# Quartered first-layer loads of the memory and its projection weights, and a final layer norm spread over the Vector, Scalar and GpSimd engines with half-row output stores

A Trainium2 kernel in raw Bass, reviewed for correctness before it was run.

## The reference

~~~python
import jax, jax.numpy as jnp
from jax import lax
import numpy as np
D_MODEL = 1024
BATCH = 1
SEQ = 256
DEPTH = 2
MEM_LEN = 256
HEAD_DIM = 64
POOL_WINDOWS = (2, 4, 8, 16)
POOL_WIDTH = D_MODEL // 4
POOL_GROUP = POOL_WIDTH // len(POOL_WINDOWS)
DSA_HEADS = 8
DSA_WIDTH = DSA_HEADS * HEAD_DIM
DSA_PATTERNS = ((128, 1), (512, 4), (2048, 16))
DSA_BLOCK = 128
MEM_HEADS = 4
MEM_WIDTH = MEM_HEADS * HEAD_DIM
MIX_WIDTH = POOL_WIDTH + DSA_WIDTH + MEM_WIDTH
IN_WIDTH = POOL_WIDTH + 3 * DSA_WIDTH + MEM_WIDTH
SPLITS = (POOL_WIDTH, POOL_WIDTH + DSA_WIDTH, POOL_WIDTH + 2 * DSA_WIDTH, POOL_WIDTH + 3 * DSA_WIDTH)
ROPE_THETA = 500000.0
ROT_DIM = HEAD_DIM // 4
N_EXPERTS = 64
TOP_K = 8
N_GROUPS = 8
TOPK_GROUPS = 4
D_EXPERT = 256
D_SHARED = 256
ROUTED_SCALE = 2.5
MOE_BLOCK = 128
LN_EPS = 1e-5
DEEPNORM_ALPHA = (2 * DEPTH) ** 0.25
DEEPNORM_BETA = (8 * DEPTH) ** -0.25
kernel_name = "hybrid_pool_dilated_mem_moe_deepnorm"
F32 = jnp.float32
def layer_norm(x, g, b):
    xf = x.astype(F32)
    mu = xf.mean(-1, keepdims=True)
    var = jnp.square(xf - mu).mean(-1, keepdims=True)
    return ((xf - mu) * lax.rsqrt(var + LN_EPS) * g.astype(F32) + b.astype(F32)).astype(x.dtype)
def rope_tables(S):
    pos = jnp.arange(S, dtype=F32)
    inv = ROPE_THETA ** (-jnp.arange(0, ROT_DIM, 2, dtype=F32) / ROT_DIM)
    ang = pos[:, None] * inv[None, :]
    return jnp.cos(ang), jnp.sin(ang)
def partial_rotary(x, cos, sin):
    half = ROT_DIM // 2
    xr = x[..., :ROT_DIM].astype(F32)
    x1, x2 = xr[..., :half], xr[..., half:]
    c, s = cos[None, :, None, :], sin[None, :, None, :]
    rot = jnp.concatenate([x1 * c - x2 * s, x2 * c + x1 * s], axis=-1).astype(x.dtype)
    return jnp.concatenate([rot, x[..., ROT_DIM:]], axis=-1)
def multiscale_pool(u, w_pool, pool_scale):
    B, S, _ = u.shape
    grp = u.astype(F32).reshape(B, S, len(POOL_WINDOWS), POOL_GROUP)
    csum = jnp.cumsum(grp, axis=1)
    t = jnp.arange(S)
    outs = []
    for g, w in enumerate(POOL_WINDOWS):
        cg = csum[:, :, g]
        lag = jnp.pad(cg, ((0, 0), (w, 0), (0, 0)))[:, :S]
        cnt = jnp.minimum(t + 1, w).astype(F32)[None, :, None]
        outs.append((cg - lag) / cnt - grp[:, :, g])
    pooled = jnp.stack(outs, axis=2).astype(u.dtype)
    mixed = jnp.einsum('bsgc,gcd->bsgd', pooled, w_pool)
    return mixed.reshape(B, S, POOL_WIDTH) * pool_scale
def dilated_window_branch(q, k, v, dilation, lookback):
    B, S, H, Dh = q.shape
    L = S // dilation
    nb = -(-L // DSA_BLOCK)
    Lp = nb * DSA_BLOCK
    def split(a):
        a = a.reshape(B, L, dilation, H, Dh)
        return jnp.pad(a, ((0, 0), (0, Lp - L), (0, 0), (0, 0), (0, 0)))
    def band(a):
        a = jnp.pad(split(a), ((0, 0), (DSA_BLOCK, 0), (0, 0), (0, 0), (0, 0)))
        a = a.reshape(B, nb + 1, DSA_BLOCK, dilation, H, Dh)
        return jnp.concatenate([a[:, :-1], a[:, 1:]], axis=2)
    qs = split(q).reshape(B, nb, DSA_BLOCK, dilation, H, Dh).astype(F32)
    kb, vb = band(k).astype(F32), band(v).astype(F32)
    s = jnp.einsum('bnqrhd,bnkrhd->bnrhqk', qs, kb) * (Dh ** -0.5)
    qi = jnp.arange(DSA_BLOCK)[:, None]
    kj = jnp.arange(2 * DSA_BLOCK)[None, :]
    diff = qi + DSA_BLOCK - kj
    key_row = (jnp.arange(nb)[:, None, None] - 1) * DSA_BLOCK + kj[None]
    valid = ((diff >= 0) & (diff <= lookback))[None] & (key_row >= 0)
    s = jnp.where(valid[None, :, None, None], s, -jnp.inf)
    m = s.max(-1, keepdims=True)
    p = jnp.exp(s - m)
    den = p.sum(-1, keepdims=True)
    o = jnp.einsum('bnrhqk,bnkrhd->bnqrhd', p / den, vb)
    lse = (m + jnp.log(den))[..., 0]
    o = o.reshape(B, Lp, dilation, H, Dh)[:, :L].reshape(B, S, H, Dh)
    lse = lse.transpose(0, 1, 4, 2, 3).reshape(B, Lp, dilation, H)[:, :L].reshape(B, S, H)
    return o, lse
def dilated_attention(q, k, v):
    outs, lses = [], []
    for window, dilation in DSA_PATTERNS:
        o, lse = dilated_window_branch(q, k, v, dilation, window // dilation)
        outs.append(o)
        lses.append(lse)
    wts = jax.nn.softmax(jnp.stack(lses, axis=0), axis=0)
    return jnp.einsum('pbsh,pbshd->bshd', wts, jnp.stack(outs, axis=0))
def memory_attention(q, k, v):
    s = jnp.einsum('bshd,bmhd->bhsm', q.astype(F32), k.astype(F32)) * (HEAD_DIM ** -0.5)
    p = jax.nn.softmax(s, axis=-1)
    return jnp.einsum('bhsm,bmhd->bshd', p, v.astype(F32))
def hybrid_mixer(x, mem, w_in, w_pool, pool_scale, w_mem_kv, w_out, cos, sin):
    B, S, _ = x.shape
    h = x @ w_in
    u, q, k, v, qm = jnp.split(h, list(SPLITS), axis=-1)
    heads = lambda a: a.reshape(a.shape[0], a.shape[1], -1, HEAD_DIM)
    q = partial_rotary(heads(q), cos, sin)
    k = partial_rotary(heads(k), cos, sin)
    y_pool = multiscale_pool(u, w_pool, pool_scale)
    y_dsa = dilated_attention(q, k, heads(v)).astype(x.dtype).reshape(B, S, DSA_WIDTH)
    km, vm = jnp.split(mem @ w_mem_kv, 2, axis=-1)
    y_mem = memory_attention(heads(qm), heads(km), heads(vm)).astype(x.dtype).reshape(B, S, MEM_WIDTH)
    return jnp.concatenate([y_pool, y_dsa, y_mem], axis=-1) @ w_out
def swiglu(x, wg, wu, wd):
    return (jax.nn.silu(x @ wg) * (x @ wu)) @ wd
def route(xf, w_router, router_bias):
    N = xf.shape[0]
    scores = jax.nn.sigmoid((xf @ w_router).astype(F32))
    biased = scores + router_bias.astype(F32)
    grp_score = lax.top_k(biased.reshape(N, N_GROUPS, -1), 2)[0].sum(-1)
    _, grp_idx = lax.top_k(grp_score, TOPK_GROUPS)
    grp_mask = jax.nn.one_hot(grp_idx, N_GROUPS, dtype=F32).sum(-2) > 0
    expert_mask = jnp.repeat(grp_mask, N_EXPERTS // N_GROUPS, axis=-1)
    _, top_idx = lax.top_k(jnp.where(expert_mask, biased, -jnp.inf), TOP_K)
    top_w = jnp.take_along_axis(scores, top_idx, axis=-1)
    top_w = top_w / top_w.sum(-1, keepdims=True) * ROUTED_SCALE
    return top_idx, top_w
def routed_experts(xf, top_idx, top_w, w_gate, w_up, w_down):
    N, D = xf.shape
    A = N * TOP_K
    e_flat = top_idx.reshape(A)
    tok_flat = jnp.repeat(jnp.arange(N, dtype=jnp.int32), TOP_K)
    order = jnp.argsort(e_flat)
    e_sorted, tok_sorted = e_flat[order], tok_flat[order]
    w_sorted = top_w.reshape(A)[order]
    counts = jnp.bincount(e_flat, length=N_EXPERTS)
    padded = (counts + MOE_BLOCK - 1) // MOE_BLOCK * MOE_BLOCK
    pend = jnp.cumsum(padded)
    pstart = pend - padded
    start = jnp.cumsum(counts) - counts
    dest = pstart[e_sorted] + jnp.arange(A) - start[e_sorted]
    n_blocks = -(-A // MOE_BLOCK) + N_EXPERTS
    rows_tok = jnp.zeros((n_blocks * MOE_BLOCK,), jnp.int32).at[dest].set(tok_sorted)
    block_e = jnp.minimum(jnp.searchsorted(pend, jnp.arange(n_blocks) * MOE_BLOCK, side='right'), N_EXPERTS - 1)
    xb = xf[rows_tok].reshape(n_blocks, MOE_BLOCK, D)
    def expert_block(args):
        xblk, e = args
        return swiglu(xblk, w_gate[e], w_up[e], w_down[e])
    yb = lax.map(expert_block, (xb, block_e)).reshape(n_blocks * MOE_BLOCK, D)
    contrib = yb[dest] * w_sorted[:, None].astype(yb.dtype)
    return jax.ops.segment_sum(contrib, tok_sorted, num_segments=N)
def moe_ffn(x, w_router, router_bias, w_gate, w_up, w_down, ws_gate, ws_up, ws_down):
    B, S, D = x.shape
    xf = x.reshape(B * S, D)
    top_idx, top_w = route(xf, w_router, router_bias)
    y = routed_experts(xf, top_idx, top_w, w_gate, w_up, w_down) + swiglu(xf, ws_gate, ws_up, ws_down)
    return y.reshape(B, S, D)
def setup_inputs(seed: int = 0) -> dict:
    key = jax.random.key(seed)
    ks = jax.random.split(key, 20)
    nrm = lambda k, shape, scale: jax.random.normal(k, shape, F32) * scale
    L, D, E = DEPTH, D_MODEL, N_EXPERTS
    return {
        "x": nrm(ks[0], (BATCH, SEQ, D), 1.0),
        "mem": nrm(ks[1], (BATCH, MEM_LEN, D), 1.0),
        "w_in": nrm(ks[2], (L, D, IN_WIDTH), D ** -0.5),
        "w_pool": nrm(ks[3], (L, len(POOL_WINDOWS), POOL_GROUP, POOL_GROUP), POOL_GROUP ** -0.5),
        "pool_scale": 1.0 + nrm(ks[4], (L, POOL_WIDTH), 0.1),
        "w_mem_kv": nrm(ks[5], (L, D, 2 * MEM_WIDTH), D ** -0.5),
        "w_out": nrm(ks[6], (L, MIX_WIDTH, D), MIX_WIDTH ** -0.5 * DEEPNORM_BETA),
        "ln1_g": 1.0 + nrm(ks[7], (L, D), 0.02),
        "ln1_b": nrm(ks[8], (L, D), 0.02),
        "w_router": nrm(ks[9], (L, D, E), D ** -0.5),
        "router_bias": nrm(ks[10], (L, E), 0.01),
        "w_gate": nrm(ks[11], (L, E, D, D_EXPERT), D ** -0.5),
        "w_up": nrm(ks[12], (L, E, D, D_EXPERT), D ** -0.5),
        "w_down": nrm(ks[13], (L, E, D_EXPERT, D), D_EXPERT ** -0.5 * DEEPNORM_BETA),
        "ws_gate": nrm(ks[14], (L, D, D_SHARED), D ** -0.5),
        "ws_up": nrm(ks[15], (L, D, D_SHARED), D ** -0.5),
        "ws_down": nrm(ks[16], (L, D_SHARED, D), D_SHARED ** -0.5 * DEEPNORM_BETA),
        "ln2_g": 1.0 + nrm(ks[17], (L, D), 0.02),
        "ln2_b": nrm(ks[18], (L, D), 0.02),
    }
def reference(x, mem, w_in, w_pool, pool_scale, w_mem_kv, w_out, ln1_g, ln1_b, w_router, router_bias,
              w_gate, w_up, w_down, ws_gate, ws_up, ws_down, ln2_g, ln2_b):
    cos, sin = rope_tables(x.shape[1])
    for l in range(DEPTH):
        mix = hybrid_mixer(x, mem, w_in[l], w_pool[l], pool_scale[l], w_mem_kv[l], w_out[l], cos, sin)
        x = layer_norm(DEEPNORM_ALPHA * x + mix, ln1_g[l], ln1_b[l])
        ffn = moe_ffn(x, w_router[l], router_bias[l], w_gate[l], w_up[l], w_down[l],
                      ws_gate[l], ws_up[l], ws_down[l])
        x = layer_norm(DEEPNORM_ALPHA * x + ffn, ln2_g[l], ln2_b[l])
    return x
_drawn_inputs = setup_inputs
def setup_inputs(seed=0):
    import zlib
    import numpy as np
    out = dict(_drawn_inputs(seed))
    spreads = {}
    factors = {}
    for name, (base, spread) in spreads.items():
        noise = np.random.default_rng([zlib.crc32(name.encode()), seed]).standard_normal(out[name].shape)
        drawn = base * np.exp(spread * noise) if base else spread * noise
        out[name] = __import__('jax').numpy.asarray(drawn.astype(out[name].dtype))
    for name, factor in factors.items():
        out[name] = (out[name] * factor).astype(out[name].dtype)
    return out
~~~

## The kernel before

This version passed the check below.

Parts that the change does not touch are left out, as marked.

~~~python
from contextlib import ExitStack
import numpy as np
import concourse.bass as bass
from concourse import mybir
F32 = mybir.dt.float32
BF16 = mybir.dt.bfloat16
I32 = mybir.dt.int32
ALU = mybir.AluOpType
ACT = mybir.ActivationFunctionType
AX = mybir.AxisListType
P = 128
DEPTH, D, S = 2, 1024, 256
NT = S // P
KD = D // P
HD = 64
DSA_HEADS, MEM_HEADS = 8, 4
SCALE = HD ** -0.5
WINDOWS = (2, 4, 8, 16)
PATTERNS = ((128, 1), (512, 4), (2048, 16))
ROT = HD // 4
POOL_W = D // 4
E, TOPK, GROUPS, TOP_GROUPS = 64, 8, 8, 4
F = 256
KF = F // P
SLOTS = 32
PAIRS = E // 2
SMALL_W = KD * E + E + 2 * HD + 2
SCRATCH = 9920
BLOCKS = PAIRS // 2
USES = [len(range(g, PAIRS, 3)) for g in range(3)]
ROUNDS = P // SLOTS
ROUTED_SCALE = 2.5
ALPHA = float((2 * DEPTH) ** 0.25)
EPS = 1e-5
BIG = 1e30
GONE = -3e38
CONSTS = {}
# ... lines 38 to 42 left out
NCONST = _at
# ... lines 44 to 77 left out
ROTATE = list(range(32))
ROTATE[0:ROT] = [d + ROT // 2 for d in range(ROT // 2)] + list(range(ROT // 2))
HEAD_PAIRS = (DSA_HEADS + MEM_HEADS) // 2
DSA_PAIRS = DSA_HEADS // 2
# ... lines 82 to 94 left out
BANK_OF, ORDER = {}, {}
# ... lines 96 to 101 left out
CHUNKS = ["kv", "q", "k", "v", "uqm", "wo0", "wo1", "sgu", "sd"]
LAST_USE = ["vm", "raw1", "raw3", "v1", "qm", "wo2", "wo3", "sh1", "acc3"]
W_CHUNK = KD * 512
def build(nc, x, xt, memt, dense, shared_dn, small_w, ln1_g, ln1_b, w_gu, w_dn, ln2_g, ln2_b,
          consts, before_ones, pool_mat, out):
    with ExitStack() as ctx:
        def sb(name, shape, dt=F32):
            return ctx.enter_context(nc.sbuf_tensor(name, shape, dt))
        def sem(name):
            return ctx.enter_context(nc.semaphore(name))
        bank = [ctx.enter_context(nc.psum_tensor(f"bank{i}", [P, 512], F32)) for i in range(8)]
        acc = bank[0:4]
        G, H, Y = bank[4], bank[5], bank[6:8]
# ... lines 115 to 181 left out
        GU = [slots[:, i, 0:2 * W_CHUNK].rearrange("p (e j k n) -> p e j k n", e=2, j=2, k=KD) for i in range(3)]
        DN = [slots[:, i, 2 * W_CHUNK:].rearrange("p (e k n) -> p e k n", e=2, k=KF) for i in range(3)]
        region = [slots[:, 2, i * W_CHUNK:(i + 1) * W_CHUNK] for i in range(3)]
        W = [r.rearrange("p (k n) -> p k n", k=KD) for r in region]
# ... lines 186 to 200 left out
        mv = small[:, 32:36].rearrange("p (t n) -> p t n", t=NT)
        rstd = small[:, 36:38]
        stats = small[:, 38:62].rearrange("p (t h n) -> p t h n", t=NT, h=2)
        wsum = small[:, 62:64]
# ... lines 205 to 216 left out
        pool_in = sem("pool_in")
        ln_in = sem("ln_in")
        chunk_in = [[sem(f"chunk_in{i}_{h}") for h in range(2)] for i in range(3)]
        memt_in = [sem(f"memt_in{h}") for h in range(2)]
        xt_in = sem("xt_in")
        x_ready = sem("x_ready")
        qk_sb = sem("qk_sb")
        negm_rd = sem("negm_rd")
        exp_rd = sem("exp_rd")
        p_rd = sem("p_rd")
        var_rd = sem("var_rd")
        varp_rd = sem("varp_rd")
        rstd_rd = sem("rstd_rd")
        power_set = sem("power_set")
        chosen_rd = sem("chosen_rd")
        route_rd = sem("route_rd")
        w3_rd = sem("w3_rd")
        split_hi = sem("split_hi")
        split_rs = sem("split_rs")
        split_rd = sem("split_rd")
        ssilu = sem("ssilu")
        dve_link = sem("dve_link")
        out_done = sem("out_done")
        class Pass:
            def __init__(self, tag):
                self.sel_rd = sem(f"{tag}_sel_rd")
                self.g_full = sem(f"{tag}_g_full")
                self.g_sb = sem(f"{tag}_g_sb")
                self.selT_ps = sem(f"{tag}_selT_ps")
                self.selT_sb = sem(f"{tag}_selT_sb")
                self.h_full = sem(f"{tag}_h_full")
                self.silu_rd = sem(f"{tag}_silu_rd")
                self.h_rd = sem(f"{tag}_h_rd")
                self.hT_ps = sem(f"{tag}_hT_ps")
                self.hT_sb = sem(f"{tag}_hT_sb")
                self.y_full = sem(f"{tag}_y_full")
                self.hi_rd = sem(f"{tag}_hi_rd")
                self.res_rd = sem(f"{tag}_res_rd")
                self.mid_rd = sem(f"{tag}_mid_rd")
                self.lo_rd = sem(f"{tag}_lo_rd")
                self.comb = sem(f"{tag}_comb")
                self.w_in = [[sem(f"{tag}_{w}_in{b}") for b in range(3)] for w in ("gu", "dn")]
                self.pos_rd = sem(f"{tag}_pos_rd")
        main = Pass("main")
        more = [Pass(f"more{l}") for l in range(DEPTH)]
        block = ctx.enter_context(nc.Block())
        def stand_alone(eng):
            eng.sem_inc(carried, 1)
        def x_at(l, i, t):
            return x_ready, 4 * l + 2 * i + t + 2
        def x_before(l):
# ... lines 268 to 274 left out
        def pairs_of_pass(base, body, start=0, ahead=None):
            for q in range(start, PAIRS):
                body(base + q, q, q % 3, q % 2, q // 3, q == 0, q == PAIRS - 1)
                if q == PAIRS // 2 and ahead is not None:
                    ahead()
        count_in = {}
# ... lines 281 to 307 left out
        def _(sp):
            def chunk(l, c):
# ... lines 310 to 313 left out
                if name == "sd":
                    sp.dma_start(region[r][:, 0:KF * D], shared_dn[l]).then_inc(chunk_in[r][0], 16)
                    sp.sem_inc(chunk_in[r][1], 16)
                else:
                    for h in range(2):
                        a, z = h * W_CHUNK // 2, (h + 1) * W_CHUNK // 2
                        sp.dma_start(region[r][:, a:z], dense[l, c][:, a:z]).then_inc(chunk_in[r][h], 16)
            def load_gu(ps, l, q, g):
                sp.dma_start(slots[:, g, 0:2 * W_CHUNK], w_gu[l * PAIRS + q]).then_inc(ps.w_in[0][g], 16)
            def load_dn(ps, l, q, g):
                sp.dma_start(slots[:, g, 2 * W_CHUNK:], w_dn[l * PAIRS + q]).then_inc(ps.w_in[1][g], 16)
            def norms(l, g_, b_):
                sp.dma_start(lng, g_.rearrange("l (o d) -> l o d", o=1)[l].to_broadcast([P, D])).then_inc(ln_in, 16)
                sp.dma_start(lnb, b_.rearrange("l (o d) -> l o d", o=1)[l].to_broadcast([P, D])).then_inc(ln_in, 16)
            def run(ps, l, turn, round_):
                base = turn * PAIRS
                if round_ is not None:
                    for q in range(3):
                        load_gu(ps, l, q, q)
                        load_dn(ps, l, q, q)
                def body(n, q, g, b, use, first, last):
                    sp.wait_ge(ps.h_full, n - 2)
                    load_gu(ps, l, q, g)
                    sp.wait_ge(ps.y_full, 2 * (n - 2))
                    load_dn(ps, l, q, g)
                pairs_of_pass(base, body, 3, (lambda: load_count(sp, l)) if round_ is None else None)
                if round_ is not None:
                    sp.wait_ge(ps.comb, base + PAIRS)
                    stand_alone(sp)
            for l in range(DEPTH):
                last = (l - 1) * PAIRS + PAIRS - 3
                if l:
                    sp.wait_ge(main.h_full, last + 1)
                mt = memT[l].rearrange("p k s -> p (k s)")
                r = region[0]
                for h in range(2):
                    a, z = h * KD * S // 2, (h + 1) * KD * S // 2
                    sp.dma_start(mt[:, a:z], memt[:, a:z]).then_inc(memt_in[h], 16)
                    a, z = h * W_CHUNK // 2, (h + 1) * W_CHUNK // 2
                    sp.dma_start(r[:, a:z], dense[l, 0][:, a:z]).then_inc(chunk_in[0][h], 16)
                if l == 0:
                    sp.dma_start(xT[:].rearrange("p k s -> p (k s)"), xt).then_inc(xt_in, 16)
                chunk(l, 1)
                if l == 0:
                    sp.dma_start(cst[:], consts).then_inc(const_in, 16)
                    sp.dma_start(bo[:], before_ones).then_inc(const_in, 16)
                else:
                    sp.wait_ge(main.y_full, 2 * last + 2)
                chunk(l, 2)
                if l:
                    sp.wait_ge(main.y_full, 2 * (l * PAIRS - 1))
                load_gu(main, l, 0, 0)
                load_dn(main, l, 0, 0)
                if l == 0:
                    sp.dma_start(xs[:], x[0].rearrange("(t p) d -> p t d", p=P)).then_inc(x_in, 16)
                else:
                    sp.wait_ge(*x_before(l))
                sp.dma_start(sw[:], small_w[l]).then_inc(small_in, 16)
                sp.dma_start(r8[:], pool_mat).then_inc(pool_in, 16)
                chunk(l, 3)
                for c in range(4, 6):
                    chunk(l, c)
                load_gu(main, l, 1, 1)
                load_dn(main, l, 1, 1)
                chunk(l, 6)
                chunk(l, 7)
                sp.wait_ge(*full_at(l, "pooled"))
                norms(l, ln1_g, ln1_b)
                chunk(l, 8)
                sp.wait_ge(*x_at(l, 0, NT - 1))
                norms(l, ln2_g, ln2_b)
                sp.wait_ge(*full_at(l, "sh1"))
                load_gu(main, l, 2, 2)
                sp.wait_ge(*full_at(l, "acc3"))
                load_dn(main, l, 2, 2)
                run(main, l, l, None)
                with sp.If(count_in[sp.engine, l] > SLOTS):
                    rounds(sp, l, run)
                    sp.nop()
                with sp.Else():
                    sp.nop()
            for t in range(NT):
                sp.wait_ge(*x_at(DEPTH - 1, 1, t))
                sp.dma_start(out[0, t * P:(t + 1) * P, :], xs[:, t, :]).then_inc(out_done, 16)
            sp.wait_ge(out_done, 16 * NT)
        @block.tensor
        def _(pe):
            def fill(l, name):
                pe.wait_ge(*free_at(l, name))
                return bank[BANK_OF[name]]
            def filled(l, name, ins):
                ins.then_inc(full[BANK_OF[name]], 1)
            def chunk_wait(l, c, halves=(0, 1)):
                for h in halves:
                    pe.wait_ge(chunk_in[c % 3][h], 48 * l + 16 * (c // 3) + 16)
            def gather(ps, B, quarter, buf, to=G):
                for kk in range(2):
                    k = 2 * quarter + kk
                    for t in range(NT):
                        for s in range(3):
                            m = pe.matmul(to[:].rearrange("p (k x t c) -> p k x t c", k=2, x=4, t=NT)[:, kk, :, t, :],
                                          xsp[:, t, s, k::KD], sel[:, buf, t, :].rearrange("p (x c) -> p x c", x=4),
                                          start=s == 0, stop=s == 2)
                m.then_inc(ps.g_full, 1)
            def turn_sel(ps, q):
                if ps is not main:
                    stand_alone(pe)
                gb = G[:].bitcast(BF16)
                half = sel[:, q // 2 % 2, :, 64 * (q % 2):64 * (q % 2) + 64]
                for t in range(NT):
                    pe.transpose(gb[64 * t:64 * t + 64, 0:P], half[:, t, :], identb[:])
                for t in range(NT):
                    wq = w3[:, t].rearrange("p (r e) s -> p r (e s)", e=2)
                    m = pe.matmul(G[64 * t:64 * t + 64, 256:262], half[:, t, :], wq[:, q, :],
                                  start=True, stop=True)
                m.then_inc(ps.selT_ps, 1)
# ... lines 430 to 458 left out
            def run(ps, l, turn, round_):
# ... lines 460 to 469 left out
                def body(n, q, g, b, use, first, last):
# ... lines 471 to 504 left out
                                for a in range(2):
                                    r0 = 64 * t + 32 * a
                                    m = pe.matmul(Y[half][r0:r0 + 32, :], hT[:, kc * P + 64 * a + 32 * t:kc * P + 64 * a + 32 * t + 32],
                                                  DN[g][:, a, kc, half * 512:(half + 1) * 512],
                                                  start=kc == 0, stop=kc == KF - 1)
                        m.then_inc(ps.y_full, 1)
                    if not last:
                        if filling:
                            pe.wait_ge(ps.g_sb, fills + 2)
                        else:
                            pe.wait_ge(ps.selT_sb, n + 1)
                        turn_sel(ps, q + 1)
                pairs_of_pass(base, body, 0, (lambda: load_count(pe, l)) if round_ is None else None)
                combine(ps, base + PAIRS - 1, 1)
            within = ExitStack()
            more_rounds(pe, run)
            for l in range(DEPTH):
                begin(pe, l, within)
                o = fill(l, "kmT")
                for j in range(2):
                    for k in range(KD):
                        if j == 0 and k % 4 == 0:
                            chunk_wait(l, 0, (k // 4,))
                            pe.wait_ge(memt_in[k // 4], 16 * l + 16)
                        m = pe.matmul(o[:, j * S:(j + 1) * S], W[0][:, k, j * P:(j + 1) * P], memT[l][:, k, :],
                                      start=k == 0, stop=k == KD - 1)
                filled(l, "kmT", m)
                o = fill(l, "vm")
                for t in range(2):
                    for k in range(KD):
                        m = pe.matmul(o[:, t * 256:(t + 1) * 256], memT[l][:, k, t * P:(t + 1) * P], W[0][:, k, 256:512],
                                      start=k == 0, stop=k == KD - 1)
                filled(l, "vm", m)
                if l == 0:
                    pe.wait_ge(xt_in, 16)
                else:
                    for t in range(NT):
                        pe.wait_ge(x_ready, 4 * l + t)
                        for j in range(2):
                            name = f"xTa{2 * t + j}"
                            o = fill(l, name)
                            for kk in range(4):
                                m = pe.transpose(o[:, kk * P:(kk + 1) * P], xs[:, t, 4 * j + kk::KD], ident)
                            filled(l, name, m)
                    for g in range(4):
                        pe.wait_ge(*read_at(l, f"xTa{g}"))
                for i in range(4):
                    c = 1 + i // 2
                    o = fill(l, f"raw{i}")
                    for j in range(2):
                        for k in range(KD):
                            if i % 2 == 0 and j == 0 and k % 4 == 0:
                                chunk_wait(l, c, (k // 4,))
                            m = pe.matmul(o[:, j * S:(j + 1) * S], W[c][:, k, (2 * (i % 2) + j) * P:(2 * (i % 2) + j + 1) * P],
# ... lines 559 to 607 left out
                def project(i, ks):
# ... lines 609 to 614 left out
                    for k in ks:
                        pe.wait_ge(*read_at(l, "pmix" if k < 2 else f"o{k - 2}"))
                        first = not any(j == i for j, _ in begun)
                        begun.add((i, k))
# ... lines 619 to 712 left out
                def turn_tile(t):
                    pe.wait_ge(*x_at(l, 0, t))
                    for j in range(2):
                        name = f"xTb{2 * t + j}"
# ... lines 717 to 760 left out
        @block.scalar
        def _(act):
            def copy(out_, in_, **kw):
                return act.activation(out_, in_, ACT.Copy, **kw)
            def take(l, name):
                act.wait_ge(*full_at(l, name))
                return bank[BANK_OF[name]]
            def evac(l, name, dst):
                copy(dst, take(l, name)[:, :]).then_inc(read[BANK_OF[name]], 1)
            def run(ps, l, turn, round_):
                base = turn * PAIRS
                first_fill = turn * 4 * BLOCKS
                def g_quarter(B, quarter, src=G):
                    act.wait_ge(ps.g_full, first_fill + 4 * B + quarter + 1)
                    dst = xg[B % 2][:, 2 * quarter:2 * quarter + 2].rearrange("p k r e s -> p (k r e s)")
                    copy(dst, src[:, :]).then_inc(ps.g_sb, 1)
                for f in range(4):
                    g_quarter(0, f, bank[4 + f])
                def body(n, q, g, b, use, first, last):
                    act.wait_ge(ps.h_full, n + 1)
                    act.activation(sg[:, 0, :], H[:, 0:F], ACT.Silu).then_inc(ps.silu_rd, 1)
                    if q // 2 + 1 < BLOCKS:
                        for f in range(2):
                            g_quarter(q // 2 + 1, 2 * (q % 2) + f)
                    act.wait_ge(ps.selT_sb, n + 1)
                    for half in range(2):
                        act.wait_ge(ps.y_full, 2 * n + half + 1)
                        copy(ysp[:, 0, half * 512:(half + 1) * 512], Y[half][:, :], scale=wslot[:, b:b + 1])\
                            .then_inc(ps.hi_rd, 1)
                    for half in range(2):
                        act.wait_ge(ps.res_rd, 2 * n + half + 1)
                        copy(ysp[:, 1, half * 512:(half + 1) * 512], yres[:, half * 512:(half + 1) * 512])\
                            .then_inc(ps.mid_rd, 1)
# ... lines 794 to 798 left out
            for l in range(DEPTH):
                begin(act, l, within)
                if l == 0:
                    act.wait_ge(power_set, 1)
                prepare(ACT.Exp)
                evac(l, "kmT", kmT.rearrange("p k s -> p (k s)"))
# ... lines 805 to 810 left out
                for i in range(4):
                    if i >= 2:
                        act.wait_ge(qk_sb, 4 * l + i - 1)
                    evac(l, f"raw{i}", raw[:, i % 2, :])
                def exps(c):
                    i = c % 2
                    for h in range(2):
                        u = 2 * c + h
                        act.wait_ge(negm_rd, 2 * HEAD_PAIRS * l + u + 1)
                        for t in range(NT):
                            if c < DSA_PAIRS:
# ... lines 822 to 826 left out
                            m = act.activation(prob_of(c)[:, h, a:z], src, ACT.Exp, bias=negm[i][:, 2 * h + t:2 * h + t + 1],
                                               scale=SCALE, accum_out=den[i][:, 2 * h + t:2 * h + t + 1])
                        m.then_inc(*((exp_rd, 1) if c < DSA_PAIRS else (read[BANK_OF[f"s{u}"]], 1)))
                def turned(c):
                    w = 3 * P if c < DSA_PAIRS else 4 * P
                    if c:
                        act.wait_ge(*full_at(l, f"o{c - 1}"))
                    for h in range(2):
                        name = f"pT{2 * c + h}"
                        s_ = take(l, name)
                        copy(pT[:, h, 0:w], s_[:, 0:w]).then_inc(read[BANK_OF[name]], 1)
                def heads_out(c):
                    name = f"o{c}"
                    copy(mixT[:, 2 + c, :], take(l, name)[:, 0:S]).then_inc(read[BANK_OF[name]], 1)
                exps(0)
                evac(l, "v0", vv[:, 0, :])
# ... lines 843 to 862 left out
                def split(t, part):
                    if part == 0:
                        act.wait_ge(*x_at(l, 0, t))
                        copy(xsp[:, t, 0, :], xs[:, t, :]).then_inc(split_hi, 1)
                    else:
                        act.wait_ge(split_rs, 2 * l + t + 1)
                        copy(xsp[:, t, 1, :], xres[:, t, :]).then_inc(split_hi, 1)
                def turned_tile(t):
                    for j in range(2):
                        name = f"xTb{2 * t + j}"
                        copy(xT[:, 4 * j:4 * j + 4, t * P:(t + 1) * P],
                             take(l, name)[:, :].rearrange("p (k s) -> p k s", k=4)).then_inc(read[BANK_OF[name]], 1)
                def exp_logits(t):
                    name = f"logit{t}"
                    act.activation(sig[:, t * E:(t + 1) * E], take(l, name)[:, 0:E], ACT.Exp, scale=-1.0)\
                        .then_inc(read[BANK_OF[name]], 1)
                def shared_silu(t):
                    act.wait_ge(*full_at(l, f"sh{t}"))
                    act.activation(sg[:, t, :], bank[BANK_OF[f"sh{t}"]][:, 0:F], ACT.Silu).then_inc(ssilu, 1)
                turned_tile(0)
                split(0, 0)
                exp_logits(0)
                turned_tile(1)
                split(1, 0)
                exp_logits(1)
                prepare(ACT.Silu)
                split(0, 1)
                shared_silu(0)
                shared_silu(1)
                evac(l, "shT", hT)
                split(1, 1)
                run(main, l, l, None)
                branch(act, l, within)
        @block.vector
        def _(dve):
            dve.memset(small[:], 0.0)
            dve.memset(power[:], -0.5).then_inc(power_set, 1)
            for s_ in [*read, x_ready]:
                dve.sem_inc(s_, 1)
            dve.wait_ge(const_in, 32)
            dve.tensor_copy(identb[:], ident).then_inc(setup_done, 1)
            links = [0]
            def link(ins):
                links[0] += 1
                ins.then_inc(dve_link, 1)
                dve.wait_ge(dve_link, links[0])
            def take(l, name):
                dve.wait_ge(*full_at(l, name))
                return bank[BANK_OF[name]]
            def evac(l, name, dst):
                dve.tensor_copy(dst, take(l, name)[:, :]).then_inc(read[BANK_OF[name]], 1)
            def residual_stats(l, i, t, names):
                for h in range(2):
                    v = xs[:, t, h * 512:(h + 1) * 512]
                    dve.scalar_tensor_tensor(v, v, ALPHA, take(l, names[h])[:, :], ALU.mult, ALU.add)\
                        .then_inc(read[BANK_OF[names[h]]], 1)
                for h in range(2):
                    dve.wait_ge(*read_at(l, names[h]))
                    m = dve.bn_stats(stats[:, t, h, :], xs[:, t, h * 512:(h + 1) * 512])
                link(m)
                dve.bn_aggr(mv[:, t, :], stats[:, t, :, :]).then_inc(var_rd, 1)
            def normalised(l, i, t):
                dve.wait_ge(rstd_rd, 4 * l + 2 * i + t + 1)
                dve.wait_ge(ln_in, 64 * l + 32 * i + 32)
                v = xs[:, t, :]
                link(dve.scalar_tensor_tensor(v, v, mv[:, t, 0:1], lng, ALU.subtract, ALU.mult))
                dve.scalar_tensor_tensor(v, v, rstd[:, t:t + 1], lnb, ALU.mult, ALU.add).then_inc(x_ready, 1)
            def split_residual(l, t):
                dve.wait_ge(split_hi, 4 * l + t + 1)
                dve.tensor_tensor(xres[:, t, :], xs[:, t, :], xsp[:, t, 0, :], ALU.subtract).then_inc(split_rs, 1)
            def split_last(l, t):
                dve.wait_ge(split_hi, 4 * l + 2 + t + 1)
                dve.tensor_tensor(xsp[:, t, 2, :], xres[:, t, :], xsp[:, t, 1, :], ALU.subtract).then_inc(split_rd, 1)
            def weights(l, t):
                def tile(v, n=E):
# ... lines 938 to 952 left out
            def run(ps, l, turn, round_):
                base = turn * PAIRS
                if round_ is not None:
                    dve.tensor_scalar(pos, pos, -float(SLOTS), None, ALU.add).then_inc(ps.pos_rd, 1)
                    dve.wait_ge(ps.pos_rd, round_ + 1)
                slots = cc("slot").unsqueeze(1).to_broadcast([P, 4, SLOTS])
# ... lines 959 to 982 left out
                def body(n, q, g, b, use, first, last):
                    if q % 2 == 0 and q // 2 + 1 < BLOCKS:
                        if not first:
                            dve.wait_ge(ps.selT_ps, n)
                        build_sel(q // 2 + 1)
                    dve.wait_ge(ps.silu_rd, n + 1)
                    dve.tensor_tensor(hh[:, 0, :], sg[:, 0, :], H[:, F:2 * F], ALU.mult).then_inc(ps.h_rd, 1)
                    dve.wait_ge(ps.hT_ps, n + 1)
                    dve.tensor_copy(hT[:, 0:F], H[:, 0:F]).then_inc(ps.hT_sb, 1)
                    dve.wait_ge(ps.selT_sb, n + 1)
                    if not first:
                        dve.wait_ge(ps.lo_rd, 2 * n)
                    for half in range(2):
                        dve.wait_ge(ps.hi_rd, 2 * n + half + 1)
                        dve.scalar_tensor_tensor(yres[:, half * 512:(half + 1) * 512], Y[half][:, :], wslot[:, b:b + 1],
                                                 ysp[:, 0, half * 512:(half + 1) * 512], ALU.mult, ALU.subtract)\
                            .then_inc(ps.res_rd, 1)
                    if not last:
                        take_selT(n + 1, 1 - b)
                    for half in range(2):
                        dve.wait_ge(ps.mid_rd, 2 * n + half + 1)
                        dve.tensor_tensor(ysp[:, 2, half * 512:(half + 1) * 512], yres[:, half * 512:(half + 1) * 512],
                                          ysp[:, 1, half * 512:(half + 1) * 512], ALU.subtract).then_inc(ps.lo_rd, 1)
                pairs_of_pass(base, body, 0, (lambda: load_count(dve, l)) if round_ is None else None)
                if round_ is not None:
                    dve.wait_ge(ps.comb, base + PAIRS)
            def last_norm(l):
                dve.wait_ge(main.comb, l * PAIRS + PAIRS)
                for t in range(NT):
                    residual_stats(l, 1, t, (f"acc{2 * t}", f"acc{2 * t + 1}"))
                for t in range(NT):
                    normalised(l, 1, t)
            within = ExitStack()
            more_rounds(dve, run)
            for l in range(DEPTH):
                begin(dve, l, within)
                if l:
                    last_norm(l - 1)
                    t, j = 1, 1
                    dve.tensor_copy(xT[:, 4 * j:4 * j + 4, t * P:(t + 1) * P],
                                    take(l, "xTa3")[:, :].rearrange("p (k s) -> p k s", k=4)).then_inc(read[BANK_OF["xTa3"]], 1)
                cos2 = cc("cos").unsqueeze(1).to_broadcast([P, 2, S])
                sin2 = cc("sin").unsqueeze(1).to_broadcast([P, 2, S])
                for i in range(4):
                    dve.wait_ge(*read_at(l, f"raw{i}"))
                    dst = qkT[:, 2 * i:2 * i + 2, :]
                    rt2 = rt.rearrange("p (c s) -> p c s", s=S)
                    if i:
                        dve.wait_ge(qk_sb, 4 * l + i)
                    dve.tensor_tensor(dst, raw[:, i % 2, :].rearrange("p (c s) -> p c s", s=S), cos2, ALU.mult)
                    link(dve.stream_shuffle(rt, raw[:, i % 2, :], ROTATE))
                    link(dve.tensor_tensor(rt2, rt2, sin2, ALU.mult))
                    dve.tensor_tensor(dst, dst, rt2, ALU.add).then_inc(qk_sb, 1)
                def pool_scaled():
                    dve.wait_ge(small_in, 16 * l + 16)
                    o = take(l, "pmix")
                    for j in range(2):
                        m = dve.tensor_scalar(mixT[:, j, :], o[:, j * S:(j + 1) * S], psc[:, j:j + 1], None, ALU.mult)
                    m.then_inc(read[BANK_OF["pmix"]], 1)
                def maxima(c):
# ... lines 1043 to 1046 left out
                    for h in range(2):
# ... lines 1048 to 1056 left out
                        else:
                            link(dve.tensor_reduce(mx_, o[:, :].rearrange("p (t s) -> p t s", t=NT), AX.X, ALU.max))
                        dve.tensor_scalar(negm[i][:, 2 * h:2 * h + 2], mx_, -SCALE, None, ALU.mult).then_inc(negm_rd, 1)
                def normalise(c):
                    i = c % 2
# ... lines 1062 to 1092 left out
                def choose(t):
# ... lines 1094 to 1119 left out
                    m3 = masked_.rearrange("p (j k) -> p j k", k=8)
                    link(dve.tensor_tensor(m3, b3, rank_.unsqueeze(2).to_broadcast([P, GROUPS, 8]), ALU.mult))
                    link(dve.tensor_tensor(m3, m3, gneg_.unsqueeze(2).to_broadcast([P, GROUPS, 8]), ALU.add))
                    stand_alone(dve)
                    link(dve.max(tile(top, 8), masked_))
# ... lines 1125 to 1128 left out
                def expert_outputs(t):
                    dve.wait_ge(ssilu, 2 * l + t + 1)
                    name = f"sh{t}"
                    dve.tensor_tensor(hh[:, t, :], sg[:, t, :], take(l, name)[:, F:2 * F], ALU.mult)\
                        .then_inc(read[BANK_OF[name]], 1)
                residual_stats(l, 0, 1, ("wo2", "wo3"))
                normalised(l, 0, 1)
                choose(0)
                choose(1)
                for t in range(NT):
                    expert_outputs(t)
                o = take(l, "cum")
                link(dve.scalar_tensor_tensor(pos, o[:, 0:NT * E], 1.0, chosen, ALU.add, ALU.mult))
                dve.tensor_reduce(cntf, o[:, NT * E:2 * NT * E], AX.X, ALU.max).then_inc(read[BANK_OF["cum"]], 1)
                link(dve.tensor_scalar(pos, pos, -1.0, None, ALU.add))
                run(main, l, l, None)
                branch(dve, l, within)
            last_norm(DEPTH - 1)
        @block.gpsimd
        def _(pool):
            for l in range(DEPTH):
                for i in range(2):
                    for t in range(NT):
                        n = 4 * l + 2 * i + t + 1
                        pool.wait_ge(var_rd, n)
                        pool.tensor_scalar(varp[:, t:t + 1], mv[:, t, 1:2], EPS, None, ALU.add).then_inc(varp_rd, 1)
                        pool.wait_ge(varp_rd, n)
                        pool.tensor_tensor(rstd[:, t:t + 1], varp[:, t:t + 1], power[:, 0:1], ALU.pow).then_inc(rstd_rd, 1)
def kernel(**inputs):
    import concourse.bacc as bacc
    from concourse.bass_utils import run_bass_kernel_spmd
    nc = bacc.Bacc("TRN2", target_bir_lowering=False, num_devices=1, dynamic_dma_scratch_size=1024)
    a = {n: np.asarray(v) for n, v in inputs.items()}
    def by_row(w, parts):
        return w.reshape(DEPTH, P, KD, w.shape[-1])[..., parts].reshape(DEPTH, P, -1)
    w_in, cols = a["w_in"], np.arange(a["w_in"].shape[-1])
    q0, qm0 = POOL_W, POOL_W + 3 * 512
    chunks = [by_row(a["w_mem_kv"], cols[0:512])]
    chunks += [by_row(w_in, cols[q0 + 512 * i:q0 + 512 * i + 512]) for i in range(3)]
    chunks += [by_row(w_in, np.concatenate([cols[0:POOL_W], cols[qm0:]]))]
    w_out = a["w_out"].reshape(DEPTH, KD, P, D).transpose(0, 2, 1, 3)
    chunks += [w_out[..., 512 * i:512 * i + 512].reshape(DEPTH, P, -1) for i in range(2)]
    chunks += [by_row(np.concatenate([a["ws_gate"], a["ws_up"]], axis=-1), slice(None))]
    groups = a["w_pool"].reshape(DEPTH, 2, 2, HD, HD).transpose(0, 2, 3, 1, 4).reshape(DEPTH, P, 2 * HD)
    scale = a["pool_scale"].reshape(DEPTH, 2, P).transpose(0, 2, 1)
    bias = np.repeat(a["router_bias"][:, None, :], P, axis=1)
    gate, up = [a[n].reshape(DEPTH * PAIRS, 2, P, KD * F) for n in ("w_gate", "w_up")]
    gate_up = np.stack([gate, up], axis=2).transpose(0, 3, 1, 2, 4).reshape(DEPTH * PAIRS, P, -1)
    down = a["w_down"].reshape(DEPTH * PAIRS, 2, P, KF * D).transpose(0, 2, 1, 3).reshape(DEPTH * PAIRS, P, -1)
    consts, before_ones, pool_mat = constants()
    given = {
        "x": a["x"], "xt": a["x"][0].T.reshape(P, KD * S), "memt": a["mem"][0].T.reshape(P, KD * S),
        "dense": np.stack(chunks, axis=1), "shared_dn": a["ws_down"].reshape(DEPTH, P, KF * D),
        "small_w": np.concatenate([by_row(a["w_router"], slice(None)), bias, groups, scale], axis=2),
        "ln1_g": a["ln1_g"], "ln1_b": a["ln1_b"], "w_gu": gate_up, "w_dn": down, "ln2_g": a["ln2_g"], "ln2_b": a["ln2_b"],
        "consts": consts, "before_ones": before_ones, "pool_mat": pool_mat}
    arrays, args = {}, []
    for name, v in given.items():
        v = np.ascontiguousarray(v)
        arrays[f"in_{name}"] = v
        args.append(nc.dram_tensor(f"in_{name}", v.shape, mybir.dt.from_np(v.dtype), kind="ExternalInput").ap())
    args.append(nc.dram_tensor("out_x", (1, S, D), F32, kind="ExternalOutput").ap())
# ... lines 1191 to 1194 left out
~~~

## The change

The change shortens both ends of the kernel. At the start, `memt` and dense chunk 0 arrive in four quarters, so the first `kmT` matmuls can begin after two contraction slices instead of four. At the end, the Vector engine centres both row tiles without waiting for the reciprocal deviation. It then finishes tile 1, while ScalarE scales tile 0 and GpSimd adds its bias. Each half row is stored as soon as it is ready.

~~~diff
--- before.py
+++ after.py
@@ -236,8 +236,12 @@
         split_rd = sem("split_rd")
         ssilu = sem("ssilu")
         dve_link = sem("dve_link")
         out_done = sem("out_done")
+        first_in = [sem(f"first_in{i}") for i in range(4)]
+        centred = sem("centred")
+        scaled = sem("scaled")
+        out_rd = [sem(f"out_rd{t}") for t in range(NT)]
         class Pass:
             def __init__(self, tag):
                 self.sel_rd = sem(f"{tag}_sel_rd")
                 self.g_full = sem(f"{tag}_g_full")
@@ -345,9 +349,14 @@
                 if l:
                     sp.wait_ge(main.h_full, last + 1)
                 mt = memT[l].rearrange("p k s -> p (k s)")
                 r = region[0]
-                for h in range(2):
+                for i in range(4 if l == 0 else 0):
+                    a, z = i * KD * S // 4, (i + 1) * KD * S // 4
+                    sp.dma_start(mt[:, a:z], memt[:, a:z]).then_inc(first_in[i], 16)
+                    a, z = i * W_CHUNK // 4, (i + 1) * W_CHUNK // 4
+                    sp.dma_start(r[:, a:z], dense[l, 0][:, a:z]).then_inc(first_in[i], 16)
+                for h in range(2 if l else 0):
                     a, z = h * KD * S // 2, (h + 1) * KD * S // 2
                     sp.dma_start(mt[:, a:z], memt[:, a:z]).then_inc(memt_in[h], 16)
                     a, z = h * W_CHUNK // 2, (h + 1) * W_CHUNK // 2
                     sp.dma_start(r[:, a:z], dense[l, 0][:, a:z]).then_inc(chunk_in[0][h], 16)
@@ -391,12 +400,14 @@
                     rounds(sp, l, run)
                     sp.nop()
                 with sp.Else():
                     sp.nop()
-            for t in range(NT):
-                sp.wait_ge(*x_at(DEPTH - 1, 1, t))
-                sp.dma_start(out[0, t * P:(t + 1) * P, :], xs[:, t, :]).then_inc(out_done, 16)
-            sp.wait_ge(out_done, 16 * NT)
+            for t in (1, 0):
+                for h in range(2):
+                    sp.wait_ge(out_rd[t], h + 1)
+                    a, z = h * D // 2, (h + 1) * D // 2
+                    sp.dma_start(out[0, t * P:(t + 1) * P, a:z], xs[:, t, a:z]).then_inc(out_done, 16)
+            sp.wait_ge(out_done, 16 * 2 * NT)
         @block.tensor
         def _(pe):
             def fill(l, name):
                 pe.wait_ge(*free_at(l, name))
@@ -404,9 +415,9 @@
             def filled(l, name, ins):
                 ins.then_inc(full[BANK_OF[name]], 1)
             def chunk_wait(l, c, halves=(0, 1)):
                 for h in halves:
-                    pe.wait_ge(chunk_in[c % 3][h], 48 * l + 16 * (c // 3) + 16)
+                    pe.wait_ge(chunk_in[c % 3][h], 48 * l + 16 * (c // 3) + (16 if c % 3 else 0))
             def gather(ps, B, quarter, buf, to=G):
                 for kk in range(2):
                     k = 2 * quarter + kk
                     for t in range(NT):
@@ -522,11 +533,13 @@
                 begin(pe, l, within)
                 o = fill(l, "kmT")
                 for j in range(2):
                     for k in range(KD):
-                        if j == 0 and k % 4 == 0:
+                        if l == 0 and j == 0 and k % 2 == 0:
+                            pe.wait_ge(first_in[k // 2], 32)
+                        if l and j == 0 and k % 4 == 0:
                             chunk_wait(l, 0, (k // 4,))
-                            pe.wait_ge(memt_in[k // 4], 16 * l + 16)
+                            pe.wait_ge(memt_in[k // 4], 16)
                         m = pe.matmul(o[:, j * S:(j + 1) * S], W[0][:, k, j * P:(j + 1) * P], memT[l][:, k, :],
                                       start=k == 0, stop=k == KD - 1)
                 filled(l, "kmT", m)
                 o = fill(l, "vm")
@@ -892,8 +905,13 @@
                 evac(l, "shT", hT)
                 split(1, 1)
                 run(main, l, l, None)
                 branch(act, l, within)
+            act.wait_ge(centred, 1)
+            act.wait_ge(rstd_rd, 4 * DEPTH - 1)
+            for h in range(2):
+                v = xs[:, 0, h * 512:(h + 1) * 512]
+                copy(v, v, scale=rstd[:, 0:1]).then_inc(scaled, 1)
         @block.vector
         def _(dve):
             dve.memset(small[:], 0.0)
             dve.memset(power[:], -0.5).then_inc(power_set, 1)
@@ -1009,10 +1027,22 @@
             def last_norm(l):
                 dve.wait_ge(main.comb, l * PAIRS + PAIRS)
                 for t in range(NT):
                     residual_stats(l, 1, t, (f"acc{2 * t}", f"acc{2 * t + 1}"))
-                for t in range(NT):
-                    normalised(l, 1, t)
+                if l < DEPTH - 1:
+                    for t in range(NT):
+                        normalised(l, 1, t)
+                else:
+                    dve.wait_ge(ln_in, 64 * l + 64)
+                    for t in range(NT):
+                        m = dve.scalar_tensor_tensor(xs[:, t, :], xs[:, t, :], mv[:, t, 0:1], lng, ALU.subtract, ALU.mult)
+                        m.then_inc(centred, 1)
+                    dve.wait_ge(rstd_rd, 4 * l + 4)
+                    dve.wait_ge(centred, 2)
+                    for h in range(2):
+                        v = xs[:, 1, h * 512:(h + 1) * 512]
+                        dve.scalar_tensor_tensor(v, v, rstd[:, 1:2], lnb[:, h * 512:(h + 1) * 512], ALU.mult, ALU.add)\
+                            .then_inc(out_rd[1], 1)
             within = ExitStack()
             more_rounds(dve, run)
             for l in range(DEPTH):
                 begin(dve, l, within)
@@ -1153,8 +1183,12 @@
                         pool.wait_ge(var_rd, n)
                         pool.tensor_scalar(varp[:, t:t + 1], mv[:, t, 1:2], EPS, None, ALU.add).then_inc(varp_rd, 1)
                         pool.wait_ge(varp_rd, n)
                         pool.tensor_tensor(rstd[:, t:t + 1], varp[:, t:t + 1], power[:, 0:1], ALU.pow).then_inc(rstd_rd, 1)
+            for h in range(2):
+                v = xs[:, 0, h * 512:(h + 1) * 512]
+                pool.wait_ge(scaled, h + 1)
+                pool.tensor_tensor(v, v, lnb[:, h * 512:(h + 1) * 512], ALU.add).then_inc(out_rd[0], 1)
 def kernel(**inputs):
     import concourse.bacc as bacc
     from concourse.bass_utils import run_bass_kernel_spmd
     nc = bacc.Bacc("TRN2", target_bir_lowering=False, num_devices=1, dynamic_dma_scratch_size=1024)
~~~

## The check

The check is the build for the chip, then a run in the instruction-level simulator with its race detector on. The run must end, and the outputs must be finite and agree with the reference within bounds. The ways it can end:

A. it passes
B. a data race: two accesses to the same memory (SBUF, PSUM or DRAM) that nothing orders, a PSUM bank conflict among them
C. a semaphore race: a wait that different increments can meet, or an increment or clear that is not ordered with a wait and can change what the wait sees
D. deadlock or hang: instructions wait on each other for ever, whether the build finds the cycle, the simulator stops, or the run times out
E. NaN or inf turns up in an output or on the way
F. wrong values: finite, but they differ from the reference by more than the check allows
G. a read of memory that was never written or still holds another tile's data, or an access out of bounds
H. the build refuses the kernel: no space, an operand or instruction that the hardware rules do not allow, or a check of the builder such as low-precision accumulation
I. the chip stops the program with an error

## The review, before the run

**Final norm, statistics to centring (least trusted).** `residual_stats` ends with `dve.bn_aggr(mv[:, t, :], ...).then_inc(var_rd, 1)` and does not wait for it. The old `normalised` began with `dve.wait_ge(rstd_rd, 4 * l + 2 * i + t + 1)`. GpSimd raises that count only after `pool.wait_ge(var_rd, n)`, so this wait also proved that `bn_aggr` had landed before `mv[:, t, 0:1]` was read.

The new last-layer branch reads `mv[:, t, 0:1]` after only `dve.wait_ge(ln_in, 64 * l + 64)`. That counts the norm-weight DMAs and says nothing of `bn_aggr`. The `rstd_rd` wait for 8 now comes after both centring operations.

- Tile 0: after its `bn_aggr`, `residual_stats` for tile 1 waits on `read_at` and on `link(m)`. Both belong to later Vector instructions, so the first aggregate is covered by in-order completion.
- Tile 1: its `bn_aggr` is the last instruction of `residual_stats`. Next come the `ln_in` wait, the tile 0 centring, and the tile 1 centring that reads `mv[:, 1, 0:1]`. Nothing waits on `var_rd` = 8, `rstd_rd` = 8 or any later Vector increment.

This is a same-engine read after write with one operation between. The Trainium skill's page "VectorE: DVE Perf Modes" says a same-engine read-after-write is not made safe by the drain, though one intervening operation removed the stale read it measured. The values would therefore probably be right.

A detector that needs a semaphore edge will still object. The kernel's habits suggest that it does. `bn_stats` waits on `read_at` although another operation stands between. The rotary loop waits on its own `qk_sb` before reusing `rt`. `normalised` links its two in-place steps.

**Rest of the final norm.**
- `xs` before centring: the residual writes are waited through `read_at`, and the `bn_stats` reads through `link`.
- Vector tile 1: `centred` >= 2 and `rstd_rd` >= 8 order the second step.
- ScalarE: `centred` >= 1 and `rstd_rd` >= 4*2-1 = 7. Layer 1, i=1, t=0 gives n = 7, which is `rstd[:, 0:1]`.
- GpSimd: `scaled` >= h+1 orders `xs[:, 0, half]`. `lnb` is ordered transitively: `ln_in`, Vector `centred`, ScalarE `scaled`, GpSimd. It touches no PSUM.
- Halves are 512 wide and disjoint. A per-partition `scale` on `ACT.Copy` is already used for `ysp`.
- Stores: `out_rd[1]` and `out_rd[0]` each receive two in-order increments from one engine. Four DMAs of 16 make 64 = `16 * 2 * NT`.
- The last layer no longer raises `x_ready` at i=1. The only visible wait for it was the old output loop, now replaced.
- ScalarE's tail follows `branch(act, l, within)` just as Vector's `last_norm(DEPTH - 1)` follows its own branch.

**First loads.** Quarter i of `memt` is `KD*S/4` columns and quarter i of chunk 0 is `W_CHUNK/4`, both covering k = 2i and 2i+1. Each `first_in[i]` gets 16 + 16, and PE waits for 32 at k = 0, 2, 4, 6. `vm` follows all four waits.

**Shifted chunk counts.** `chunk_in[0]` now misses one 16 at layer 0. Chunks 3 and 6 give 16 and 32; layer 1 gives 48, 64 and 80. The formula `48*l + 16*(c//3)` matches each. Residues 1 and 2 keep their +16. `memt_in` is raised only in layer 1, and its wait is now 16.

**Deadlock, space, numerics.** The tail waits form no cycle: Vector depends on GpSimd's `rstd_rd`, which depends only on `var_rd`. GpSimd takes its `scaled` waits after raising all eight `rstd_rd`. Eight extra semaphores should fit among the 256 on the core, of which some are reserved. The arithmetic is the same fp32 product and sum with only the association changed.

Chances: A 0.21, B 0.71, C 0.02, D 0.02, E 0.01, F 0.01, G 0.01, H 0.01, I 0.00.

Forecast: B

## The result

The version failed with a data race.

~~~text
RaceCondition: Single-core race (core 0)
READ(small) without proper synchronization with prior op WRITE(small) which is DVE instruction #1182, but this READ is only synchronized with DVE instructions through #1181.
Prior Instruction I-21184 : DVE BNStatsAggregate wait:S[dve_link]>=154 out=[dt.float32@small_set+34:[[76, 128], [1, 2]]] in=[dt.float32@small_set+50:[[76, 128], [1, 12]]]  update:S[var_rd]++1
Current Instruction I-21187 : DVE TensorScalarPtr out=[dt.float32@xs_set+1024:[[2048, 128], [1, 1024]]] in=[dt.float32@xs_set+1024:[[2048, 128], [1, 1024]], dt.float32@small_set+34:[[76, 128], [1, 1]], dt.float32@r8_set:[[2048, 128], [1, 1024]]] op0=AluOpType.subtract reverse0=False op1=AluOpType.mult reverse1=False apply_transpose=False is_tensor_scalar_addr=False is_scalar_tensor_tensor=True is_tensor_tensor_scan=False negate_second_output=False  update:S[centred]++1
~~~

## The repair

A later version passed the same check. Against the failing version:

~~~diff
--- before.py
+++ after.py
@@ -1028,18 +1028,19 @@
                 dve.wait_ge(main.comb, l * PAIRS + PAIRS)
                 for t in range(NT):
                     residual_stats(l, 1, t, (f"acc{2 * t}", f"acc{2 * t + 1}"))
                 if l < DEPTH - 1:
                     for t in range(NT):
                         normalised(l, 1, t)
                 else:
                     dve.wait_ge(ln_in, 64 * l + 64)
                     for t in range(NT):
+                        dve.wait_ge(var_rd, 4 * l + 2 + t + 1)
                         m = dve.scalar_tensor_tensor(xs[:, t, :], xs[:, t, :], mv[:, t, 0:1], lng, ALU.subtract, ALU.mult)
                         m.then_inc(centred, 1)
                     dve.wait_ge(rstd_rd, 4 * l + 4)
                     dve.wait_ge(centred, 2)
                     for h in range(2):
                         v = xs[:, 1, h * 512:(h + 1) * 512]
                         dve.scalar_tensor_tensor(v, v, rstd[:, 1:2], lnb[:, h * 512:(h + 1) * 512], ALU.mult, ALU.add)\
                             .then_inc(out_rd[1], 1)
             within = ExitStack()
~~~

## Why

The fault is in the new last-layer branch of `last_norm`, where the mean is read before anything proves that it has landed.

`residual_stats` ends with `dve.bn_aggr(mv[:, t, :], stats[:, t, :, :]).then_inc(var_rd, 1)` and does not wait for that increment. In the old code `normalised` came next. It opened with `dve.wait_ge(rstd_rd, 4 * l + 2 * i + t + 1)`. GpSimd raises `rstd_rd` to n only after `pool.wait_ge(var_rd, n)`, so that one wait covered the mean as well as the reciprocal deviation.

The change moves the `rstd_rd` wait below the two centring instructions, because centring does not use `rstd`. Centring does use `mv[:, t, 0:1]`, which the same `bn_aggr` writes. The only wait left in front is `dve.wait_ge(ln_in, 64 * l + 64)`. It counts DMAs and orders no Vector instruction of this norm.

The tool's addresses identify the tile. `mv` is `small[:, 32:36]` viewed as (t, n) with n = 2, so tile 1 occupies columns 34 and 35. The prior instruction is a `BNStatsAggregate` with output `small_set+34`. The current one reads one column at `small_set+34`, works in place on `xs_set+1024` (row tile 1 of width 1024) and raises `centred`. The pair is therefore tile 1's `bn_aggr` and tile 1's centring.

The order of Vector events is as follows:

1. Tile 0's `bn_aggr`.
2. Tile 1's residual adds and `bn_stats`, ending in `link(m)`, which waits on `dve_link`.
3. Tile 1's `bn_aggr`, which the message numbers #1182.
4. The `ln_in` wait.
5. Tile 0's centring.
6. Tile 1's centring, the read that the tool reports.

The last Vector increment waited on before step 6 is the `link` in step 2. This agrees with "only synchronized with DVE instructions through #1181". Tile 0's aggregate precedes that point and is covered; tile 1's is one instruction past it. The tile 0 centring in between adds no edge, because nothing waits on its `centred` increment before step 6.

The repair is one line inside the loop: `dve.wait_ge(var_rd, 4 * l + 2 + t + 1)`. In the last layer l = 1, so it asks for 7 at t = 0 and 8 at t = 1. `var_rd` is raised once per `bn_aggr`, four times per layer, and the eighth increment is the instruction that the tool names. The wait for 8 cannot pass before the mean is written, so this cures the race and does not merely silence the check.

The trip at t = 0 was already ordered by the `link`, so its wait for 7 looks redundant; a version with only the t = 1 wait was not run. The line cannot block for ever, since both aggregates are issued before the loop. The intended overlap remains, because centring still does not wait for GpSimd's power.

Nothing else differs in the passing version. The quartered loads, the shifted `chunk_in` counts, the ScalarE and GpSimd tail and the half-row stores therefore stand as written. The evidence does not show whether the unordered read would have returned a wrong value in the failing version.

## On a chip

Harm is possible but not shown. The Trainium skill's page "VectorE: DVE Perf Modes" reports that a `[P,1]` statistic used as the very next Vector instruction's scalar operand is read stale without a semaphore, and that one intervening Vector operation removed this. Here tile 0's 1024-column centring stands between, so the values would probably be right, though neither the page nor any run above tests `bn_aggr` in this position.

## The review in hindsight

The forecast was right in letter, line and tile. The deciding step was to ask what the removed wait had also been proving: "this wait also proved that `bn_aggr` had landed before `mv[:, t, 0:1]` was read". The review then separated tile 0, covered by the later `link`, from tile 1, whose `bn_aggr` is the last instruction before centring. The tool's "through #1181" agrees with that split.

It also avoided letting the one intervening operation decide the matter. It used the kernel's own waits across intervening operations as a sign that the detector wants a semaphore edge.

There is one small flaw. It says of the arithmetic that "only the association changed". The order of operations is unchanged: subtract, multiply by the gain, multiply by `rstd`, add the bias. Tile 0's last two steps are now separate instructions with a write of `xs` to SBUF between them. This did not affect the forecast.

## What to carry to other kernels

When a wait is moved later or removed, list every value that it ordered, not only the one it is named for. Here a wait on `rstd_rd` also ordered the mean, through GpSimd's own wait on `var_rd`. For each operand still read above the wait's new place, where no explicit drain or barrier stands between producer and read, find the last increment, attached to an engine instruction of the producing engine, that is waited on before the read, and check that this instruction is the producer or a later one. Where the producer is a DMA, check instead for a wait on its own full count, since a later DMA's increment need not show that an earlier DMA has landed. A different Vector instruction in between does not count as an edge for the race detector, even on the same engine.
